# A change to a kernel

A Trainium2 kernel in raw Bass. Each change is traced through the code before it is run; then its result is given, and at the end why.

## The inputs

From the reference program:

~~~python
D_MODEL = 1024
BATCH = 1
SEQ = 512
DEPTH = 4
N_MIXERS = 3
EXPAND = 2
D_INNER = EXPAND * D_MODEL
POOL_WINDOWS = (2, 4, 8, 16)
N_POOL_GROUPS = len(POOL_WINDOWS)
POOL_GROUP = D_INNER // N_POOL_GROUPS
CONV_WIDTH = 3
N_HEADS = 16
QK_NOPE_DIM = 128
QK_ROPE_DIM = 64
V_HEAD_DIM = D_INNER // N_HEADS
Q_LORA_RANK = 384
KV_LORA_RANK = 256
MLA_IN_DIM = Q_LORA_RANK + KV_LORA_RANK + QK_ROPE_DIM + D_INNER
ATTN_SCALE = (QK_NOPE_DIM + QK_ROPE_DIM) ** -0.5
ROPE_BASE = 10000.0
Q_BLOCK = 128
NORM_EPS = 1e-6
MAX_POS_OFFSET = 1024
N_POOL = (DEPTH + 2) // 3
N_CONV = (DEPTH + 1) // 3
N_MLA = DEPTH // 3
DEPTH_2 = 1
HEAD_DIM = 64
SWA_HEADS = 4
SWA_KV_HEADS = 2
SWA_WINDOW = 128
SWA_BLOCK = 128
MOBA_HEADS = 4
MOBA_BLOCK = 256
MOBA_TOPK = 3
MOBA_QCHUNK = 64
DN_HEADS = 4
DN_HEAD_DIM = 128
DN_CONV = 4
DN_CHUNK = 64
D_FF = 2816
FFN_CONV = 3
NEG_INF = -1e30
SWA_Q = SWA_HEADS * HEAD_DIM
SWA_KV = SWA_KV_HEADS * HEAD_DIM
MOBA_W = MOBA_HEADS * HEAD_DIM
def setup_inputs(seed=0):
    out = dict(first_inputs(seed))
    for name, value in second_inputs(seed + 1).items():
        if name != "x":
            out[name + "_2"] = value
    return out
def setup_inputs(seed=0):
    import zlib
    import numpy as np
    out = dict(_drawn_inputs(seed))
    spreads = {}
    factors = {'mla_norm': 8.0,
     'mla_q_norm': 8.0,
     'mla_kv_norm': 8.0,
     'swa_sinks_2': 64.0,
     'ffn_conv_b_2': 3.436}
    for name, (base, spread) in spreads.items():
        noise = np.random.default_rng([zlib.crc32(name.encode()), seed]).standard_normal(out[name].shape)
        drawn = base * np.exp(spread * noise) if base else spread * noise
        out[name] = __import__('jax').numpy.asarray(drawn.astype(out[name].dtype))
    for name, factor in factors.items():
        out[name] = (out[name] * factor).astype(out[name].dtype)
    return out
~~~

## The kernel

This version passes the check below. Parts that the changes do not touch are left out, as marked.

~~~python
import concourse.bass as bass
import concourse.mybir as mybir
from contextlib import ExitStack
F32 = mybir.dt.float32
F32R = mybir.dt.float32r
I32 = mybir.dt.int32
ALU = mybir.AluOpType
ACT = mybir.ActivationFunctionType
AX = mybir.AxisListType
P = 128
S = 512
D = 1024
DI = 2048
DT = D // P
IT = DI // P
# ... lines 16 to 33 left out
RING = 4
BANKS = 4
PHASES = ("pool0", "conv", "mla", "pool1", "mixer", "ffn")
PARAMS = {}
# ... lines 38 to 46 left out
CONSTS = {}
_at = 0
for _name, _n in (("ident", P), ("swap", P), ("causal", P), ("poolfix", 4 * PAD), ("freq", 2), ("phase", 2),
                  ("eps", 1), ("eps2", 1)):
    CONSTS[_name] = _at
    _at += _n
NCONSTS = _at
# ... lines 54 to 93 left out
        self.made = 0
# ... lines 95 to 101 left out
OUT_ORDER = (0, 1, 2, 4, 5, 6, 7, 3)
BIASES = 8
HEADS = range(4)
CHUNKS = S // CHUNK
PAIRS = 2 * CHUNKS
EARLY_OUT = 3
SPARE_BANK = 0
LN2 = 0.6931471805599453
FIRST_Z = "z1"
LAST_Z = "z3"
RESIDUAL_ON_PE = (0, 1, 3, 5, 6)
LOG_AND_EXP = "natural_log_exp_and_others"
def mixer_steps():
    def each(*names):
# ... lines 116 to 125 stand in the diff
        dve += (each(f"e{l + 1}") if l < LEVELS - 1 else []) + each(f"xt{l}")
        act += each(f"yc{l}") + ([("fill", 2 * l - 2), ("fill", 2 * l - 1)] if l <= BIASES // 2 else [])
    pe += [("s", 0)] + each("wh") + each("wt") + each("u") + [("s", 1), ("av", 0), ("av", 1), ("o", 0), ("su", 0), ("av", 2), ("av", 3)]
    act += each("nw") + [("avc", 0), ("avc", 1), ("ex", 0), ("oc", 0), ("avc", 2), ("avc", 3), ("ex", 1)]
    dve += [("mx", 0)] + each("uc") + [("mx", 1), ("st", 0), ("rs", 0)]
    def turned(k):
        pe.append(("t", k))
        act.append(("pc", k))
    def valued(k):
        if k >= 0:
            pe.append(("pv", k))
            act.append(("mc", k))
    for c in range(1, CHUNKS):
        a, b = 2 * c, 2 * c + 1
# ... lines 140 to 162 left out
    dve += [("rs", PAIRS - 1), "scaled"] + each("on")
# ... lines 164 to 184 left out
def program(nc, x_in, stream, params_in, consts_in, consts2_in, pos_in, out, phases):
    ctx = ExitStack()
    with ctx:
        def sb(name, shape, dt=F32, on=ctx):
            return on.enter_context(nc.sbuf_tensor(name, shape, dt))
# ... lines 190 to 192 left out
        consts = sb("consts_sb", [P, NCONSTS])
        ones = sb("ones", [P, P])
        small = sb("small", [P, 16])
        gain_both = sb("gain_both", [P, DT])
        warm = sb("warm", [P, 1])
        x = sb("x_res", [P, DT, S])
        late = ExitStack()
        x_mat = sb("x_mat", [P, 4, 4, CHUNK], F32, late)
        y_mat = sb("y_mat", [P, 4, 4, CHUNK], F32, late)
        e_mat = sb("e_mat", [P, 4, 4, CHUNK], F32, late)
        eg = sb("eg", [P, 4, 4, P], F32, late)
        sb("behind_eg", [P, 4, 4, CHUNK], F32, late)
        v_tok = sb("v_tok", [P, 4, 3, P], F32, late)
        late.close()
        late = ExitStack()
        probs = sb("probs", [P, 3, 2, S], F32, late)
        osq = sb("osq", [P, 2, 4, P], F32, late)
        probs_t = sb("probs_t", [P, 2, 2, S], F32, late)
        late.close()
        late = ExitStack()
        v_heads = sb("v_heads", [P, 2, 4, S], F32, late)
        pr = sb("pr", [P, 2, 2, S], F32, late)
        pt = sb("pt", [P, 2, 2, S], F32, late)
        late.close()
        xh = sb("xh", [P, DT, S], F32R)
        xl = sb("xl", [P, DT, S], F32R)
        w_stage = sb("w_stage", [P, RING, S])
        w_hi = sb("w_hi", [P, RING, S], F32R)
        w_lo = sb("w_lo", [P, RING, S], F32R)
        stat_over = ExitStack()
        bias_b = sb("bias_b", [P, 4, S], F32, stat_over)
        stat_over.close()
        stat_over = ExitStack()
        q_rope = sb("q_rope", [P, 2, S], F32R, stat_over)
        k_rope_h = sb("k_rope_h", [P, S], F32R, stat_over)
        k_rope_l = sb("k_rope_l", [P, S], F32R, stat_over)
        stat_over.close()
        rstd = sb("rstd", [P, S])
        std = sb("std", [P, S])
        sq = sb("sq", [P, 2, S])
# ... lines 233 to 237 left out
        spare = ExitStack()
        act_l = sb("act_l", [P, FT, S], F32R, spare)
        act_h = sb("act_h", [P, FT, S], F32R, spare)
        zone = ExitStack()
# ... lines 242 to 244 left out
        zone.close()
        zone = ExitStack()
# ... lines 247 to 251 left out
        zone.close()
        zone = ExitStack()
# ... lines 254 to 256 left out
        zone.close()
        spare.close()
        over = ExitStack()
# ... lines 260 to 271 left out
        zs = sb("zs", [P, IT, S], F32, over)
        lat_l = sb("lat_l", [P, 5, S], F32R, over)
        q_sin = sb("q_sin", [P, S], F32, over)
        qn = sb("qn", [P, 2, 2, S], F32, over)
        kn = sb("kn", [P, 2, 2, S], F32, over)
        qr = sb("qr", [P, 2, S], F32, over)
        sn = sb("sn", [P, S], F32, over)
        og = sb("og", [P, 2, S], F32, over)
        over.close()
        over = ExitStack()
        mixed = sb("mixed", [P, DT, S], F32, over)
        kb, decay = mixed[:, 0:4, :], mixed[:, 4:8, :]
        zc = sb("zc", [P, 4, S], F32, over)
        qf = sb("qf", [P, 4, S], F32, over)
        a_q = sb("a_q", [P, 2, S], F32, over)
        raw = sb("raw", [P, S], F32, over)
        rows = sb("rows", [P, S], F32, over)
# ... lines 289 to 294 stand in the diff
        b_q = sb("b_q", [P, 2, S], F32, over)
        b_k = sb("b_k", [P, 2, S], F32, over)
        xt = sb("xt", [P, 4, 4, CHUNK], F32, over)
        sb("behind_xt", [P, 4, 4, CHUNK], F32, over)
        squares_over = ExitStack()
        squares8 = sb("squares8", [P, 8, S], F32, squares_over)
# ... lines 301 to 306 stand in the diff
        cpad = sb("cpad", [P, 4 + S], F32, over)
        cols = sb("cols", [P, 4, 68], F32, over)
        ceg = sb("ceg", [P, 4, 4], F32, over)
        cbe = sb("cbe", [P, 4, 4], F32, over)
        ckd = sb("ckd", [P, 4, 4], F32, over)
        absy = std
        bias_a = cy.rearrange("p a (h k) -> p (a h) k", k=2 * P)
        egl = sb("egl", [P, 4, 8], F32, over)
        soft = sb("soft", [P, 2, 3, 2], F32, over)
        nega = sb("nega", [P, 1], F32, over)
        less_sinks = sb("less_sinks", [P, 4], F32, over)
        over.close()
        proj = ctx.enter_context(nc.psum_tensor("proj", [P, BANKS, S], F32))
# ... lines 320 to 378 left out
        mix_pe, mix_dve, mix_act = sem("mix_pe"), sem("mix_dve"), sem("mix_act")
        PE_STEP, DVE_STEP, ACT_STEP = (Steps(names) for names in mixer_steps())
# ... lines 381 to 384 left out
        def level(l):
            return consts2[:, l * CHUNK:l * CHUNK + CHUNK].unsqueeze(1).broadcast_to([P, 4, CHUNK])
        def head_bank(h, i):
            return (aux if i == 0 else proj)[:, h, :]
# ... lines 389 to 392 left out
        def lower_of(h):
            return compact(kb[:, h, :])
        def within_of(h):
            return compact(kf[:, h, :])
# ... lines 397 to 418 left out
        def par(name, f):
            at = f + PARAMS[name]
            return params[:, bass.ds(at, 1)]
        def con(name, n=1, at=0):
            return consts[:, CONSTS[name] + at:CONSTS[name] + at + n]
# ... lines 424 to 445 left out
        def stat(kind, qb):
            at = 4 * kind + 2 * (qb % 2)
            return small[:, at:at + 2]
# ... lines 449 to 481 left out
        def _(pool):
            pool.memset(ones[:, :], 1.0).then_inc(stage_free, RING)
            def lo(i, s, first):
                pool.wait_ge(hi_done, i * RING + (first + s + 1))
                at = (first + s) % RING
                pool.tensor_tensor(w_lo[:, at, :], w_stage[:, at, :], w_hi[:, at, :].bitcast(F32),
                                   ALU.subtract).then_inc(stage_free, 1)
# ... lines 489 to 516 left out
            for k in range(PAIRS - 1):
                w = pair_of(k)[3]
                pool.wait_ge(mix_dve, DVE_STEP["rs", k])
# ... lines 520 to 523 left out
                if k % 4 == 3 or k == PAIRS - 2:
                    blk = min(k // 4, 3)
                    pool.wait_ge(mix_act, ACT_STEP["osq", blk])
# ... lines 527 to 530 left out
        def _(pe):
# ... lines 532 to 534 left out
            def products(bank, blocks, rhs, first_wait=None, hold=False):
# ... lines 536 to 540 left out
                for b in range(blocks):
# ... lines 542 to 546 left out
                    cols = slice(b % 4 * P, b % 4 * P + P)
                    hi, lo = rhs(b)
                    pe.matmul(o, w_hi[:, slot, cols], hi, start=(b == 0), stop=False)
                    pe.matmul(o, w_hi[:, slot, cols], lo, start=False, stop=False)
                    mm = pe.matmul(o, w_lo[:, slot, cols], hi, start=False, stop=(b == blocks - 1))
# ... lines 552 to 586 left out
            def stats_with_last_square():
# ... lines 588 to 591 left out
                pe.matmul(aux[:, 0, :], ones[:, :], sq[:, (squares.n - 1) % 2, :], start=False, stop=True).then_inc(stat_done, 1)
            def residual_sums():
                def residual(j):
                    if j >= 3:
                        pe.wait_ge(residual_copied, j - 2)
                    pe.matmul(aux[:, 1 + j % 3, :], con("ident", P), x[:, RESIDUAL_ON_PE[j], :], start=True, stop=False)
                for j in range(3):
                    residual(j)
                for j, f in enumerate(RESIDUAL_ON_PE):
# ... lines 601 to 603 left out
                    pe.matmul(aux[:, 1 + j % 3, :], con("ident", P), y[:, f, :], start=False, stop=True).then_inc(residual_made, 1)
# ... lines 605 to 611 left out
            def latent_attention():
# ... lines 613 to 629 left out
                def up(stationary_blocks, latent, at=0):
# ... lines 631 to 637 left out
                    for b in range(stationary_blocks):
                        cols, k = slice((at + b) * P, (at + b + 1) * P), latent + b
                        pe.matmul(o, w_hi[:, slot, cols], lat_h[:, k, :], start=(b == 0), stop=False)
                        pe.matmul(o, w_hi[:, slot, cols], lat_l[:, k, :], start=False, stop=False)
                        mm = pe.matmul(o, w_lo[:, slot, cols], lat_h[:, k, :], start=False, stop=(b == stationary_blocks - 1))
# ... lines 643 to 685 left out
                def turn(p, qb):
                    for h in (1, 0):
                        pe.wait_ge(probs2_done if h else probs_done, 4 * p + qb + 1)
                        for kb in range(qb + 1):
                            keys = slice(kb * P, kb * P + P)
                            mm = pe.transpose(score_banks(qb, S)[:, h, keys], pr[:, qb % 2, h, keys], con("ident", P))
                    mm.then_inc(turned, 1)
                def values(p, qb):
# ... lines 694 to 700 left out
                    for h in range(2):
                        of_head = slice((2 * (p % 2) + h) * P, (2 * (p % 2) + h) * P + P)
                        for kb in range(qb + 1):
                            mm = pe.matmul(proj[:, h, qb * P:qb * P + P], v_heads[:, p // 2 % 2, kb, of_head],
                                           pt[:, qb % 2, h, kb * P:kb * P + P], start=(kb == 0), stop=(kb == qb))
                    mm.then_inc(pv_done, 1)
                def out_blocks(first, n):
                    o, slot = proj[:, tile.n % BANKS, :], unit.n % RING
                    for b in range(first, first + n):
# ... lines 710 to 713 left out
                        cols = slice(b % 4 * P, b % 4 * P + P)
                        pe.matmul(o, w_hi[:, slot, cols], act_h[:, b, :], start=(b == 0), stop=False)
                        pe.matmul(o, w_hi[:, slot, cols], act_l[:, b, :], start=False, stop=False)
                        mm = pe.matmul(o, w_lo[:, slot, cols], act_h[:, b, :], start=False, stop=(b == IT - 1))
# ... lines 718 to 763 left out
                out_blocks(4, 4)
                scores(p, 3)
                values(p, 1)
                turn(p, 2)
                out_blocks(8, 4)
                values(p, 2)
                turn(p, 3)
                out_blocks(12, 2)
                values(p, 3)
                out_blocks(14, 2)
                tile.up()
                for t in range(DT - 1):
                    products(tile.n % BANKS, IT, of_act)
            def made(ins, name):
# ... lines 778 to 785 stand in the diff
                    if turn:
                        mm = pe.transpose(o, moving(blk), con("ident", P))
                    else:
                        mm = pe.matmul(o, stationary(blk), moving(blk), start=True, stop=True)
                return mm
            def per_chunk(h, b, stationary, moving):
                for blk in range(4):
                    for r in (0, CHUNK):
                        mm = pe.matmul(compact(head_bank(h, b))[r:r + CHUNK, blk, :], stationary(blk, r), moving(blk, r),
                                       start=True, stop=True)
                return mm
            def ident_of(blk, r):
                at = CONSTS["ident"] + r
                return consts[r:r + CHUNK, at:at + CHUNK]
# ... lines 800 to 806 left out
            def delta_products():
                for h in HEADS:
                    pe.wait_ge(heads_in, 4 + 2 * (h + 1))
                    made(pe.matmul(head_bank(h, 0), ones[:, :], squares8[:, h, :], start=True, stop=True), ("ssk", h))
                tiles(5)
                for h in HEADS:
                    pe.wait_ge(heads_in, 12 + 2 * (h + 1))
                    pe.wait_ge(mix_act, ACT_STEP["sk", h])
                    made(pe.matmul(head_bank(h, 0), ones[:, :], squares8[:, 4 + h, :], start=True, stop=True), ("ssq", h))
                tiles(1)
                pe.wait_ge(mix_dve, DVE_STEP["g"])
                pe.wait_ge(mix_act, ACT_STEP["sq", 3])
                for blk in range(4):
                    mm = pe.transpose(head_bank(0, 0)[:, blk * 68:blk * 68 + 68], rows[0:68, blk * P:blk * P + P],
                                      consts[0:68, CONSTS["ident"]:CONSTS["ident"] + 68])
                made(mm, "rowt")
# ... lines 823 to 829 stand in the diff
                    pe.wait_ge(mix_dve, DVE_STEP["kb", h])
                    for r in (0, CHUNK):
                        at = CONSTS["ident"] + 32 + h
                        mm = pe.matmul(compact(head_bank(h, 0))[r:r + CHUNK, :, :],
                                       consts[0:64, at:at + 1].broadcast_to([64, CHUNK]),
                                       rows[0:64, :].rearrange("p (b r k) -> p b r k", r=2, k=CHUNK)[:, :, r // CHUNK, :],
                                       start=True, stop=True)
                    made(mm, ("bg", h))
                tiles(1)
                for h in HEADS:
                    pe.wait_ge(mix_act, ACT_STEP["edt", h])
                    made(per_block(h, 0, None, lambda blk: vf[:, h, blk * P:blk * P + P], turn=True), ("vt", h))
                tiles(1)
                for h in HEADS:
                    pe.wait_ge(mix_act, ACT_STEP["vb", h])
                    made(per_block(h, 0, None, lambda blk: kf[:, h, blk * P:blk * P + P], turn=True), ("kt", h))
                tiles(1)
                for h in HEADS:
                    pe.wait_ge(mix_act, ACT_STEP["kd", h])
                    made(per_chunk(h, 0, tokens_of(kf, h), tokens_of(kb, h)), ("g1", h))
                tiles(1)
                for h in HEADS:
                    pe.wait_ge(mix_dve, DVE_STEP["lt", h])
                    made(per_chunk(h, 0, tokens_of(kf, h), tokens_of(qf, h)), ("g2", h))
                tiles(1)
            def inverse():
                for h in HEADS:
                    pe.wait_ge(mix_dve, DVE_STEP["at", h])
# ... lines 858 to 861 left out
                for l in range(1, LEVELS):
                    for h in HEADS:
                        if l == 1:
                            pe.wait_ge(mix_act, ACT_STEP["xc", h])
                            pe.wait_ge(mix_dve, DVE_STEP["qd", h])
                        else:
                            pe.wait_ge(mix_dve, DVE_STEP[f"xt{l - 1}", h])
                        made(per_chunk(h, 1, chunk_of(e_mat, h), chunk_of(x_mat, h)), (f"y{l}", h))
                    for h in HEADS:
                        pe.wait_ge(mix_act, ACT_STEP[f"yc{l}", h])
# ... lines 872 to 876 left out
                for half in range(2):
                    for first in (0, 2):
                        pair = ((first, CHUNK * half), (first + 1, CHUNK - CHUNK * half))
                        for h, r in pair:
                            if half:
                                pe.wait_ge(mix_pe, PE_STEP["wh", first + 1])
                            else:
                                pe.wait_ge(mix_dve, DVE_STEP[f"xt{LEVELS - 1}", h])
                        for blk in range(4):
                            for h, r in pair:
                                mm = pe.matmul(head_bank(h, 0)[:, blk * P + r:blk * P + r + CHUNK],
# ... lines 888 to 891 left out
                for h in HEADS:
                    if h >= 2:
                        pe.wait_ge(mix_act, ACT_STEP["nw", h - 2])
# ... lines 895 to 899 left out
            def attend(k):
                _, qb, first, w = pair_of(k)
                tl = k // 4
                if k == 1:
                    pe.wait_ge(mix_dve, DVE_STEP["uc", 1])
                if k >= 2:
                    pe.wait_ge(mix_act, ACT_STEP["ex", k - 2])
                if k % 2 == 0 and k >= 6:
                    pe.wait_ge(mix_act, ACT_STEP["mc", k - 5])
# ... lines 909 to 914 left out
            def new_values(c):
                r = CHUNK * (c % 2)
                toks = slice(c * CHUNK, c * CHUNK + CHUNK)
                pe.wait_ge(mix_dve, DVE_STEP["st", c - 1])
# ... lines 919 to 922 left out
            def output_and_update(c, last_value):
                blk, r = c // 2, CHUNK * (c % 2)
                toks = slice(c * CHUNK, c * CHUNK + CHUNK)
                if c:
                    pe.wait_ge(mix_act, ACT_STEP["oc", c - 1] if last_value < 0 else
                               max(ACT_STEP["oc", c - 1], ACT_STEP["mc", last_value]))
# ... lines 929 to 931 left out
                    pe.wait_ge(mix_dve, DVE_STEP["vn", c])
                else:
                    pe.wait_ge(mix_dve, DVE_STEP["uc", 3])
# ... lines 935 to 945 left out
            def turn_values_in(blk):
                if blk < 2:
                    pe.wait_ge(mix_act, ACT_STEP["nw", 2 + blk])
                else:
                    pe.wait_ge(mix_act, ACT_STEP["avc", blk - 2])
                for i, v in enumerate((a_kv[:, 1, :], b_v[:, 0, :], b_v[:, 1, :])):
                    mm = pe.transpose(aux[:, 2 + blk % 2, i * P:i * P + P], v[:, blk * P:blk * P + P], con("ident", P))
                made(mm, ("av", blk))
            def turn(k):
                w = pair_of(k)[3]
                pe.wait_ge(mix_act, ACT_STEP["pc", k - 1] if k else ACT_STEP["avc", 3])
                if k < PAIRS - 1:
                    pe.wait_ge(pair_scaled, k + 1)
                else:
                    pe.wait_ge(mix_dve, DVE_STEP["scaled"])
                for t in range(2):
                    for kb_ in range(w // P):
                        mm = pe.transpose(aux[:, 2 + t, kb_ * P:kb_ * P + P],
                                          probs[:, k % 3, t, kb_ * P:kb_ * P + P], con("ident", P))
                made(mm, ("t", k))
            def values(k, outputs_read):
# ... lines 967 to 969 left out
                if among_scores(k):
                    pe.wait_ge(mix_act, max(ACT_STEP["pc", k], ACT_STEP["ex", k + 3]))
                else:
                    pe.wait_ge(mix_act, max(ACT_STEP["pc", k], ACT_STEP["oc", outputs_read]))
                    if k:
                        pe.wait_ge(mix_act, ACT_STEP["mc", k - 2 if among_scores(k - 1) else k - 1])
                for kb_ in range(w // P):
                    for t, head in enumerate(pair_heads(tl)):
                        at = 64 * t if tl < 2 else P + 64 * head
                        mm = pe.matmul(values_bank(k)[64 * t:64 * t + 64, :],
                                       v_tok[:, first // P + kb_, at // P, at % P:at % P + 64],
# ... lines 981 to 983 left out
            def output_sums(blk):
                pe.wait_ge(mix_act, ACT_STEP["osq", blk] if blk < 2 else max(ACT_STEP["osq", blk], ACT_STEP["nl", blk - 2]))
                made(pe.matmul(norm_bank(blk), ones[:, :], squares_of(blk), start=True, stop=True), ("ns", blk))
            def hybrid_mixer():
# ... lines 988 to 1006 left out
                pe.wait_ge(mix_act, max(ACT_STEP["ex", PAIRS - 2], ACT_STEP["mc", PAIRS - 5]))
                pe.wait_ge(mix_dve, DVE_STEP["vn", CHUNKS - 1])
                output_sums(0)
                output_sums(1)
                pe.wait_ge(mix_act, ACT_STEP["ex", PAIRS - 1])
# ... lines 1012 to 1026 left out
                pe.wait_ge(mix_act, ACT_STEP["nl", 2])
# ... lines 1028 to 1030 left out
            def out_products(k):
                pe.wait_ge(al_done, al.n + k + 1)
                hi, lo = of_mixed(k)
                for t in range(TOGETHER):
# ... lines 1035 to 1037 left out
                    o, slot, cols = proj[:, (tile.n + t) % BANKS, :], unit.n % RING, slice(b % 4 * P, b % 4 * P + P)
                    pe.matmul(o, w_hi[:, slot, cols], hi, start=(k == 0), stop=False)
                    pe.matmul(o, w_hi[:, slot, cols], lo, start=False, stop=False)
                    mm = pe.matmul(o, w_lo[:, slot, cols], hi, start=False, stop=(k == DT - 1))
# ... lines 1042 to 1044 left out
            def together(tiles_of, first_wait, ks):
                pe.wait_ge(taken, tile.now(TOGETHER))
                for k in range(ks):
                    first_wait(k)
                    hi, lo = tiles_of(k)
                    for t in range(TOGETHER):
# ... lines 1051 to 1053 left out
                        o, slot, cols = proj[:, (tile.n + t) % BANKS, :], unit.n % RING, slice(b % 4 * P, b % 4 * P + P)
                        pe.matmul(o, w_hi[:, slot, cols], hi, start=(k == 0), stop=False)
                        pe.matmul(o, w_hi[:, slot, cols], lo, start=False, stop=False)
                        mm = pe.matmul(o, w_lo[:, slot, cols], hi, start=False, stop=(k == ks - 1))
# ... lines 1058 to 1097 left out
        def _(act):
# ... lines 1099 to 1101 left out
            def his(n):
                for _ in range(n):
# ... lines 1104 to 1110 left out
                    act.activation(w_hi[:, u % RING, :], w_stage[:, u % RING, :], ACT.Copy).then_inc(hi_done, 1)
                    unit.up()
            def square(of, gain=1.0):
                if sqs.n > 1:
                    act.wait_ge(ssum_done, sqs.now() - 1)
                act.activation(sq[:, sqs.n % 2, :], of, ACT.Square, scale=gain).then_inc(sq_done, 1)
# ... lines 1117 to 1183 left out
            def operand(slot, wait, value):
                act.wait_ge(wait, value)
                act.activation(act_h[:, slot, :], prod[:, :], ACT.Copy).then_inc(ah_done, 1)
            def latent_attention():
# ... lines 1188 to 1206 left out
                for t in range(IT):
# ... lines 1208 to 1210 left out
                    act.activation(zs[:, t, :], zs[:, t, :], ACT.Silu).then_inc(silu_done, 1)
# ... lines 1212 to 1216 left out
                    if t == 14:
                        act.wait_ge(k_rot_done, 1)
                        act.activation(k_rope_h[:, :], k_rot[:, :], ACT.Copy).then_inc(k_rope_hi, 1)
                assert unit.n == attention_unit + 4
                v_tiles = iter([j for j, (kind, _, _) in enumerate(UP_TILES) if kind == "v"])
                def take_v(quad, blk):
                    j = next(v_tiles)
                    up_ready(act, j, attention_unit)
                    act.activation(v_heads[:, quad % 2, blk, :], up_bank(j), ACT.Copy).then_inc(v_taken, 1)
# ... lines 1226 to 1234 left out
                def copy_turned(p, qb):
# ... lines 1236 to 1239 left out
                    act.activation(pt[:, qb % 2, :, 0:w], score_banks(qb, w), ACT.Copy).then_inc(pt_done, 1)
                def rope_hi(p):
                    act.wait_ge(up_taken, 6 * p + 5)
                    for h in range(2):
                        half = slice(64 * h, 64 * h + 64)
                        act.activation(q_rope[half, h, :], qr[half, p % 2, :], ACT.Copy).then_inc(q_rope_hi, 1)
                def heads_hi(p):
                    for h in range(2):
                        act.wait_ge(og_done, 2 * p + h + 1)
                        act.activation(act_h[:, 2 * p + h, :], og[:, h, :], ACT.Copy).then_inc(ah_done, 1)
# ... lines 1250 to 1283 left out
            def hybrid_mixer():
                act.dma_start(consts2[:, :], consts2_in).then_inc(consts2_loaded, 16)
                ins, convs = Count(), Count()
                def made(i, name):
                    i.then_inc(mix_act, 1)
                    act.wait_ge(mix_act, ACT_STEP.next(name))
                made(act.activation(nega[32:36, :], params[32:36, PARAMS["a_log"]:PARAMS["a_log"] + 1], ACT.Exp), "nega")
                made(act.activation(nega[32:36, :], nega[32:36, :], ACT.Copy, scale=-1.0), "minus")
# ... lines 1292 to 1299 left out
                def front_tile(i):
                    kind, h = FRONT[i][0], int(FRONT[i][1]) if FRONT[i] != "ba" else 0
                    if kind == "z":
                        act.wait_ge(taken, tile.now() - 1 + BANKS)
                        made(act.activation(zc[:, h, :], zc[:, h, :], ACT.Silu), ("zs", h))
                    elif kind == "v":
                        conv_tile(vf[:, h, :])
                    elif kind == "k":
                        conv_tile(kf[:, h, :], squares8[:, h, :])
                    elif kind == "q":
                        conv_tile(qf[:, h, :], squares8[:, 4 + h, :])
                for i in range(len(FRONT)):
                    his(FIRST_HIS[i] if i < len(FIRST_HIS) else 2)
                    tile.up()
                    if i:
                        front_tile(i - 1)
                tile.up()
                front_tile(len(FRONT) - 1)
                tile.n -= 1
                def his_of(tiles):
                    his(2 * tiles)
                    tile.up(tiles)
                act.wait_ge(mix_dve, DVE_STEP["ydt"])
                made(act.activation(raw[0:4, :], raw[0:4, :], ACT.Tanh, scale=0.5), "tanh")
                made(act.activation(absy[32:36, :], absy[32:36, :], ACT.Tanh, scale=0.5), "e1")
# ... lines 1325 to 1330 stand in the diff
                his_of(1)
# ... lines 1332 to 1337 stand in the diff
                act.wait_ge(mix_dve, DVE_STEP["cols"])
                made(act.activation(ceg[:, :, :], cols[:, :, 32:36], ACT.Exp), "cexp")
                for h in HEADS:
                    made(act.activation(squares8[:, 4 + h, :], squares8[:, 4 + h, :], ACT.Exp, scale=-0.5), ("rq", h))
                his_of(1)
                act.wait_ge(mix_dve, DVE_STEP["cd"])
                made(act.activation(ckd[:, :, :], ckd[:, :, :], ACT.Exp), "ckd")
                his_of(1)
                for h in HEADS:
                    act.wait_ge(mix_dve, DVE_STEP["dt", h])
                    made(act.activation(decay_of(h), decay_of(h), ACT.Exp), ("edt", h))
                his_of(1)
                for h in HEADS:
                    act.wait_ge(mix_pe, PE_STEP["vt", h])
                    for blk in range(4):
                        ins = act.activation(vbeta[:, h, blk, :], head_bank(h, 0)[:, blk * P:blk * P + P], ACT.Copy,
                                             scale=cols[:, blk, h:h + 1])
                    made(ins, ("vb", h))
                his_of(1)
                for h in HEADS:
                    act.wait_ge(mix_dve, DVE_STEP["kbe", h])
                    for blk in range(4):
                        ins = act.activation(kdec[:, h, blk, :], head_bank(h, 0)[:, blk * P:blk * P + P], ACT.Copy,
                                             scale=ckd[:, blk, h:h + 1])
                    made(ins, ("kd", h))
                his_of(3)
                for h in HEADS:
                    act.wait_ge(mix_pe, PE_STEP["x1", h])
                    made(act.activation(x_mat[:, h, :, :], compact(head_bank(h, 0)), ACT.Copy), ("xc", h))
                for h in HEADS:
                    act.wait_ge(mix_pe, PE_STEP["bg2", h])
                    made(act.activation(egl[:, h, :], head_bank(h, 1)[:, CHUNK - 1::CHUNK], ACT.Exp), ("egl", h))
                    made(act.activation(eg[:, h, :, :], blocks_of(head_bank(h, 1)), ACT.Exp), ("eg", h))
                for l in range(1, LEVELS):
                    for h in HEADS:
                        act.wait_ge(mix_pe, PE_STEP[f"y{l}", h])
                        made(act.activation(y_mat[:, h, :, :], compact(head_bank(h, 1)), ACT.Copy), (f"yc{l}", h))
                    if l == 1:
                        act.wait_ge(consts2_loaded, 16)
                        act.wait_ge(mix_dve, DVE_STEP["e1", 3])
                    for i in range(2 * l - 2, 2 * l) if l <= BIASES // 2 else ():
# ... lines 1379 to 1382 left out
                        made(act.activation(to, dist, ACT.Copy, scale=-slope), ("fill", i))
                for h in HEADS:
                    act.wait_ge(mix_pe, PE_STEP["wt", h])
                    made(act.activation(vf[:, h, :], head_bank(h, 0), ACT.Copy, scale=-1.0), ("nw", h))
                def values_in(blk):
                    act.wait_ge(mix_pe, PE_STEP["av", blk])
                    made(act.activation(v_tok[:, blk, :, :], blocks_of(aux[:, 2 + blk % 2, 0:3 * P]), ACT.Copy), ("avc", blk))
                def exponentials(k):
                    tl, w = k // 4, pair_of(k)[3]
                    act.wait_ge(mix_dve, DVE_STEP["mx", k])
# ... lines 1393 to 1403 left out
                def turned(k):
                    w = pair_of(k)[3]
                    act.wait_ge(mix_pe, PE_STEP["t", k])
                    made(act.activation(probs_t[:, k % 2, :, 0:w], aux[:, 2:4, 0:w], ACT.Copy), ("pc", k))
                def outputs_in(c):
                    act.wait_ge(mix_pe, PE_STEP["o", c])
                    made(act.activation(mixed[:, 4:8, c * CHUNK:c * CHUNK + CHUNK],
                                        aux[:, 1, 0:4 * CHUNK].rearrange("p (h k) -> p h k", k=CHUNK), ACT.Copy), ("oc", c))
                def valued(k):
# ... lines 1413 to 1416 left out
                    made(act.activation(mixed[:, tl, qb * P:qb * P + P], values_bank(k), ACT.Copy), ("mc", k))
                    if qb == 3 and tl < 3:
                        hi_of_mixed(tl)
                def hi_of_mixed(k):
                    act.activation(act_h[:, k, :], mixed[:, k, :], ACT.Copy).then_inc(ah_done, 1)
# ... lines 1422 to 1457 left out
                act.wait_ge(mix_dve, DVE_STEP["on", 3])
# ... lines 1459 to 1469 left out
            for f in range(DT):
# ... lines 1471 to 1474 left out
                if f == 4:
                    act.dma_start(params[:, DT:], params_in[:, DT:]).then_inc(consts_loaded, 16)
                    act.dma_start(consts[:, :], consts_in).then_inc(consts_loaded, 16)
# ... lines 1478 to 1483 left out
            for n, ph in enumerate(phases):
# ... lines 1485 to 1525 left out
                if ph == "ffn":
                    def gated(f, ahead_of_gate=2, ahead_of_product=2):
                        his(ahead_of_gate)
                        for t, at in enumerate((f, f + FT)):
                            act.wait_ge(taken, tile.up() + BANKS)
                            act.activation(yg[:, t, :], gpad[:, t, 0:S], ACT.Identity, bias=par("ffn_conv_b", at),
                                           scale=par("ffn_conv_w", at)).then_inc(tap_done, 1)
# ... lines 1533 to 1545 left out
                    for j, f in enumerate(RESIDUAL_ON_PE):
                        act.wait_ge(residual_made, j + 1)
                        act.activation(x[:, f, :], aux[:, 1 + j % 3, :], ACT.Copy).then_inc(residual_copied, 1)
        @block.vector
        def _(dve):
# ... lines 1551 to 1562 left out
            def add_square(total=ssum):
                dve.wait_ge(sq_done, sqs.up())
                dve.tensor_tensor(total[:, :], total[:, :], sq[:, (sqs.n - 1) % 2, :], ALU.add).then_inc(ssum_done, 1)
# ... lines 1566 to 1572 left out
            def operand_lo(f, gain, twice=False):
                dve.wait_ge(xh_done, hs.up())
                dve.scalar_tensor_tensor(xl[:, f, :], x[:, f, :], gain_both[:, bass.ds(f, 1)] if twice else par(gain, f),
                                         xh[:, f, :].bitcast(F32), ALU.mult, ALU.subtract).then_inc(xl_done, 1)
# ... lines 1577 to 1646 left out
            def rest(slot):
                als.up()
                dve.wait_ge(ah_done, als.now())
                dve.tensor_tensor(act_l[:, slot, :], prod[:, :], act_h[:, slot, :].bitcast(F32),
                                  ALU.subtract).then_inc(al_done, 1)
# ... lines 1652 to 1665 left out
            def latent_attention():
                for t in range(5):
# ... lines 1668 to 1670 left out
                    if t == 3:
                        dve.tensor_copy(total[:, :], sq[:, (sqs.n - 1) % 2, :]).then_inc(ssum_done, 1)
                    else:
                        dve.tensor_tensor(total[:, :], total[:, :], sq[:, (sqs.n - 1) % 2, :], ALU.add).then_inc(ssum_done, 1)
# ... lines 1675 to 1687 left out
                for f in range(5):
                    gain_f = par("q_norm", f) if f < 3 else par("kv_norm", f - 3)
                    dve.wait_ge(lath_done, f + 1)
                    dve.scalar_tensor_tensor(lat_l[:, f, :], lat[:, f, :], gain_f, lat_h[:, f, :].bitcast(F32),
                                             ALU.mult, ALU.subtract).then_inc(lat_done, 1)
                for t in range(IT):
                    take(dve.tensor_tensor(zs[:, t, :], bank(2), rstd[:, :], ALU.mult))
# ... lines 1695 to 1705 left out
                    if t == 15:
                        dve.wait_ge(k_rope_hi, 1)
                        dve.tensor_tensor(k_rope_l[:, :], k_rot[:, :], k_rope_h[:, :].bitcast(F32),
                                          ALU.subtract).then_inc(k_rope_lo, 1)
# ... lines 1710 to 1726 left out
                def rope_lo(p):
                    dve.wait_ge(q_rope_hi, 2 * p + 2)
                    for h in range(2):
                        mine, other = slice(64 * h, 64 * h + 64), slice(64 - 64 * h, 128 - 64 * h)
                        dve.tensor_tensor(q_rope[other, h, :], qr[mine, p % 2, :], q_rope[mine, h, :].bitcast(F32),
                                          ALU.subtract).then_inc(q_rope_lo, 1)
                def take_k(p, h):
                    took(dve.tensor_copy(kn[:, p % 2, h, :], next_up()))
                def row_max(p, qb):
# ... lines 1736 to 1738 left out
                    link(dve.tensor_tensor(diagonal, diagonal, con("causal", P).unsqueeze(1).broadcast_to([P, 2, P]), ALU.add))
# ... lines 1740 to 1750 left out
                def gated_heads(p):
                    dve.wait_ge(pv_done, 4 * p + 4)
                    for h in range(2):
                        dve.tensor_tensor(og[:, h, :], proj[:, h, :], zs[:, 2 * p + h, :], ALU.mult).then_inc(og_done, 1)
                    dve.wait_ge(og_done, 2 * p + 2)
                def heads_lo(p):
                    for h in range(2):
                        als.up()
                        dve.wait_ge(ah_done, als.now())
                        dve.tensor_tensor(act_l[:, 2 * p + h, :], og[:, h, :], act_h[:, 2 * p + h, :].bitcast(F32),
                                          ALU.subtract).then_inc(al_done, 1)
# ... lines 1762 to 1800 left out
            def hybrid_mixer():
# ... lines 1802 to 1817 left out
                def made(ins, name):
                    ins.then_inc(mix_dve, 1)
                    dve.wait_ge(mix_dve, DVE_STEP.next(name))
# ... lines 1821 to 1823 left out
                for name in FRONT:
                    if name == "ba":
# ... lines 1826 to 1828 left out
                        made(dve.scalar_tensor_tensor(absy[32:36, :], raw[32:36, :], -1.0, raw[32:36, :], ALU.mult, ALU.max), "ydt")
                        link(dve.tensor_scalar(less_sinks[:, :], params[:, PARAMS["sinks"]:PARAMS["sinks"] + 4], -1.0, None,
                                               ALU.mult))
                    elif name[0] == "z":
# ... lines 1833 to 1837 left out
                        if name == FIRST_Z:
                            link(dve.memset(rows[:, :], 0.0))
# ... lines 1840 to 1848 left out
                def normed(to, h, lengths, name, step):
                    dve.wait_ge(mix_act, ACT_STEP[step, h])
# ... lines 1851 to 1853 left out
                        made(dve.tensor_tensor(to[:, h, :], to[:, h, :], lengths, ALU.mult), (name, h))
                def norm_key(h):
                    normed(kf, h, squares8[:, h, :], "kf", "rk")
                def norm_query(h):
                    normed(qf, h, squares8[:, 4 + h, :], "qf", "rq")
                take_tile()
                dve.wait_ge(mix_act, ACT_STEP["tanh"])
                made(dve.tensor_scalar(rows[0:4, :], raw[0:4, :], 0.5, 0.5, ALU.mult, ALU.add), "beta")
                for f in range(4, DT):
                    scaled_x(f)
                dve.wait_ge(mix_act, ACT_STEP["ln"])
                link(dve.scalar_tensor_tensor(raw[32:36, :], raw[32:36, :], 0.0, absy[32:36, :], ALU.max, ALU.subtract))
                link(dve.tensor_scalar(raw[32:36, :], raw[32:36, :], LN2, nega[32:36, :], ALU.add, ALU.mult))
                link(dve.tensor_tensor_scan(rows[32:36, :], reset[32:36, :], raw[32:36, :], 0.0, ALU.mult, ALU.add))
# ... lines 1868 to 1873 stand in the diff
                norm_key(0)
                norm_key(1)
                take_tile()
                norm_key(2)
                norm_key(3)
                dve.wait_ge(mix_act, ACT_STEP["cexp"])
                link(dve.tensor_tensor(cbe[:, :, :], cols[:, :, 0:4], ceg[:, :, :], ALU.mult))
                made(dve.tensor_tensor(ckd[:, :, :], cols[:, :, 64:68], cols[:, :, 32:36], ALU.subtract), "cd")
                for h in HEADS:
                    dve.wait_ge(mix_pe, PE_STEP["bb", h])
                    made(dve.tensor_tensor(kb[:, h, :], kf[:, h, :], head_bank(h, 0), ALU.mult), ("kb", h))
                take_tile()
                norm_query(0)
                norm_query(1)
                dve.wait_ge(consts2_loaded, 16)
                mask_t = consts2[:, CONSTS2["mask_t"]:CONSTS2["mask_t"] + CHUNK].unsqueeze(1).broadcast_to([P, 4, CHUNK])
                ident_c = consts2[:, CONSTS2["ident_c"]:CONSTS2["ident_c"] + CHUNK].unsqueeze(1).broadcast_to([P, 4, CHUNK])
                for h in HEADS:
                    dve.wait_ge(mix_pe, PE_STEP["bg", h])
                    link(dve.tensor_tensor(decay_of(h), compact(head_bank(h, 0)),
                                           cols[:, :, 32 + h:33 + h].broadcast_to([P, 4, CHUNK]), ALU.subtract))
# ... lines 1895 to 1899 left out
                for h in HEADS:
                    dve.wait_ge(mix_pe, PE_STEP["kt", h])
                    for blk in range(4):
                        ins = dve.tensor_scalar(vf[:, h, blk * P:blk * P + P], head_bank(h, 0)[:, blk * P:blk * P + P],
# ... lines 1904 to 1906 left out
                for h in HEADS:
                    dve.wait_ge(mix_pe, PE_STEP["g1", h])
                    made(dve.tensor_tensor(lower_of(h), compact(head_bank(h, 0)), decay_of(h), ALU.mult), ("lt", h))
# ... lines 1910 to 1912 left out
                for h in HEADS:
                    dve.wait_ge(mix_pe, PE_STEP["g2", h])
                    made(dve.tensor_tensor(within_of(h), compact(head_bank(h, 0)), decay_of(h), ALU.mult), ("at", h))
                take_tile()
                for h in HEADS:
                    made(dve.tensor_tensor(e_mat[:, h, :, :], lower_of(h), level(1), ALU.mult), ("e1", h))
                for h in HEADS:
                    dve.wait_ge(mix_act, ACT_STEP["eg", h])
                    made(dve.tensor_tensor(blocks_of(qf[:, h, :]), blocks_of(qf[:, h, :]), eg[:, h, :, :], ALU.mult), ("qd", h))
                for l in range(1, LEVELS):
# ... lines 1923 to 1926 left out
                    for h in HEADS:
                        dve.wait_ge(mix_pe, PE_STEP[f"p{l}", h])
                        if l < LEVELS - 1:
                            link(dve.tensor_tensor(x_mat[:, h, :, :], x_mat[:, h, :, :], compact(head_bank(h, 1)),
                                                   ALU.subtract))
                        made(dve.tensor_tensor(xt[:, h, :, :], xt[:, h, :, :], compact(head_bank(h, 0)),
                                               ALU.subtract), (f"xt{l}", h))
                dve.wait_ge(std_done, stds.n)
                def scale_of(k):
                    sums = soft[:, k % 2, 1, :]
                    dve.wait_ge(mix_act, ACT_STEP["ex", k])
# ... lines 1938 to 1949 left out
                def lo_of_mixed(k):
                    als.up()
                    dve.wait_ge(ah_done, als.now())
                    dve.tensor_tensor(act_l[:, k, :], mixed[:, k, :], act_h[:, k, :].bitcast(F32),
                                      ALU.subtract).then_inc(al_done, 1)
                dve.wait_ge(mix_act, ACT_STEP["fill", BIASES - 1])
# ... lines 1956 to 1991 left out
                for blk in range(4):
                    toks = slice(blk * P, blk * P + P)
                    dve.wait_ge(mix_act, ACT_STEP["nr", blk])
# ... lines 1995 to 2011 left out
            for n, ph in enumerate(phases):
# ... lines 2013 to 2016 left out
                if ph.startswith("pool"):
                    link(dve.memset(upad[:, :, 0:PAD], 0.0))
                    for g, w in enumerate(WINDOWS):
                        for t in range(4):
                            u = upad[:, t % 2, :]
                            take(dve.tensor_tensor(u[:, PAD:PAD + S], bank(2), rstd[:, :], ALU.mult))
                            link(dve.tensor_tensor_scan(wsum[:, :], u[:, PAD:PAD + S], u[:, PAD - w:PAD - w + S],
                                                        0.0, ALU.add, ALU.subtract))
                            link(dve.tensor_tensor(wsum[:, 0:PAD], wsum[:, 0:PAD], con("poolfix", PAD, PAD * g),
                                                   ALU.mult))
                            dve.scalar_tensor_tensor(prod[:, :], wsum[:, :], 1.0 / w, u[:, PAD:PAD + S],
                                                     ALU.mult, ALU.subtract).then_inc(prod_done, 1)
# ... lines 2029 to 2096 left out
def weight_blocks(a, phase):
    import numpy as np
    out = []
    def tile(w, cols, pad=None):
        ks = w.shape[0] // P
        for k in range(ks):
            out.append(w[k * P:(k + 1) * P, cols:cols + P])
# ... lines 2104 to 2187 left out
def pack(a, phases):
# ... lines 2189 to 2194 left out
    def put(name, v, at=0):
        v = np.asarray(v).reshape(-1, P).T
        params[:, PARAMS[name] + at:PARAMS[name] + at + v.shape[1]] = v
# ... lines 2198 to 2208 left out
    consts = np.zeros((P, NCONSTS), np.float32)
    p, c = np.arange(P)[:, None], np.arange(P)[None, :]
    consts[:, CONSTS["ident"]:CONSTS["ident"] + P] = p == c
    consts[:, CONSTS["swap"]:CONSTS["swap"] + P] = (p // 64 == c // 64) & (p % 64 == (c + 32) % 64)
    consts[:, CONSTS["causal"]:CONSTS["causal"] + P] = np.where(c <= p, 0.0, -1e30)
    for g, w in enumerate(WINDOWS):
        t = np.arange(PAD)
        consts[:, CONSTS["poolfix"] + g * PAD:CONSTS["poolfix"] + (g + 1) * PAD] = w / np.minimum(t + 1, w)
# ... lines 2217 to 2219 left out
    consts[:, CONSTS["freq"]], consts[:, CONSTS["phase"]] = inv, np.float32(np.pi / 2)
    consts[:, CONSTS["freq"] + 1] = np.where(i % 64 < 32, inv, -inv)
    consts[:, CONSTS["eps"]] = EPS
    consts[:, CONSTS["eps2"]] = EPS * EPS
# ... lines 2224 to 2234 left out
    return {
        "consts2": c2,
        "x": np.ascontiguousarray(a["x"].reshape(S, DT, P).transpose(2, 1, 0)),
        "stream": stream, "params": params, "consts": consts,
        "pos": np.ascontiguousarray(np.broadcast_to(a["positions"].reshape(1, S), (P, S))),
    }
def kernel(**inputs):
# ... lines 2242 to 2250 left out
    program(nc, aps["x"], aps["stream"], aps["params"], aps["consts"], aps["consts2"], aps["pos"], out, PHASES)
    r = run_bass_kernel_spmd(nc, [arrays], core_ids=[0])
    return np.ascontiguousarray(r.results[0]["out"].transpose(2, 1, 0)).reshape(1, S, D)
~~~

## The check

Each version is built for the chip and then run in the instruction-level simulator with its race detector on. The run must end, and the outputs must be finite and agree with the reference within bounds. A version can fail by a data race, a semaphore race, a deadlock, NaN or inf, wrong values, a read of memory that it has not written, or a refusal by the build. The simulator fills memory that was never written with NaN and refuses most reads of bytes that still belong to an earlier tile.

## Change 1, to the kernel above

~~~diff
--- before.py
+++ after.py
@@ -116,10 +116,10 @@
         return [(n, h) for h in HEADS for n in names]
     pe = each("ssk") + each("ssq") + ["rowt"] + each("bb") + each("bg") + each("vt") + each("kt") + each("g1") + each("g2")
     pe += each("x1") + each("bg2")
-    dve = ["ydt", "beta", "g", "cols"] + each("kf") + ["cd"] + each("kb")
+    dve = ["ydt", "beta", "g", "rl", "cols"] + each("kf") + ["cd"] + each("kb")
     dve += [("qf", 0), ("qf", 1)] + each("dt") + [("qf", 2), ("qf", 3)] + each("kbe") + each("lt", "xt0") + each("at")
     dve += each("e1") + each("qd")
-    act = ["nega", "minus"] + each("zs") + ["tanh", "e1", "ln"] + each("sk") + each("sq") + each("rk") + ["cexp"] + each("rq") + ["ckd"]
+    act = ["nega", "minus"] + each("zs") + ["tanh", "e1", "ln"] + [("hot", 0), ("hot", 1)] + each("sk") + each("sq") + ["rh"] + each("rk") + ["cexp"] + each("rq") + ["ckd"]
     act += each("edt") + each("vb") + each("kd") + each("xc") + each("egl", "eg")
     for l in range(1, LEVELS):
         pe += each(f"y{l}") + each(f"p{l}")
@@ -289,6 +289,10 @@
         a_kv = sb("a_kv", [P, 2, S], F32, over)
         b_v = sb("b_v", [P, 2, S], F32, over)
         reset = sb("reset", [P, S], F32, over)
+        rows_over = ExitStack()
+        rows_h = sb("rows_h", [P, S], F32R, rows_over)
+        rows_l = sb("rows_l", [P, S], F32R, rows_over)
+        rows_over.close()
         cy = sb("cy", [P, 2, S], F32, over)
         kf = sb("kf", [P, 4, S], F32, over)
         vf = sb("vf", [P, 4, S], F32, over)
@@ -301,6 +305,9 @@
         squares_over.close()
         vbeta = sb("vbeta", [P, 4, 4, P], F32, over)
         kdec = sb("kdec", [P, 4, 4, P], F32, over)
+        hot_over = ExitStack()
+        hot = sb("hot", [P, 2, 4, P], F32R, hot_over)
+        hot_over.close()
         state = sb("state", [P, 4, P], F32, over)
         vnew = sb("vnew", [P, S], F32, over)
         consts2 = sb("consts2_sb", [P, NCONSTS2], F32, over)
@@ -778,8 +785,9 @@
                 ins.then_inc(mix_pe, 1)
                 PE_STEP.next(name)
             def spread_row(h, b, row):
-                return pe.matmul(head_bank(h, b), consts[0:64, CONSTS["ident"] + row:CONSTS["ident"] + row + 1]
-                                 .broadcast_to([64, P]), rows[0:64, :], start=True, stop=True)
+                one = hot[0:64, row // 32, row % 32, :]
+                pe.matmul(head_bank(h, b), one, rows_h[0:64, :], start=True, stop=False)
+                return pe.matmul(head_bank(h, b), one, rows_l[0:64, :], start=False, stop=True)
             def per_block(h, b, stationary, moving, turn=False):
                 for blk in range(4):
                     o = blocks_of(head_bank(h, b))[:, blk, :]
@@ -823,7 +831,8 @@
                 tiles(1)
                 for h in HEADS:
                     if h == 0:
-                        pe.wait_ge(mix_dve, DVE_STEP["cols"])
+                        pe.wait_ge(mix_act, ACT_STEP["hot", 1])
+                        pe.wait_ge(mix_dve, max(DVE_STEP["rl"], DVE_STEP["cols"]))
                     made(spread_row(h, 0, h), ("bb", h))
                 tiles(1)
                 for h in HEADS:
@@ -1325,6 +1334,10 @@
                 his_of(1)
                 act.preload_act_table_set(LOG_AND_EXP)
                 made(act.activation(absy[32:36, :], absy[32:36, :], ACT.Ln, bias=ones[32:36, 0:1]), "ln")
+                for i in range(2):
+                    at = CONSTS["ident"] + 32 * i
+                    made(act.activation(hot[0:64, i, :, :], consts[0:64, at:at + 4].unsqueeze(2).broadcast_to([64, 4, P]), ACT.Copy),
+                         ("hot", i))
                 for h in HEADS:
                     act.wait_ge(mix_pe, PE_STEP["ssk", h])
                     made(act.activation(squares8[:, h, :], head_bank(h, 0), ACT.Ln, bias=con("eps")), ("sk", h))
@@ -1332,6 +1345,8 @@
                 for h in HEADS:
                     act.wait_ge(mix_pe, PE_STEP["ssq", h])
                     made(act.activation(squares8[:, 4 + h, :], head_bank(h, 0), ACT.Ln, bias=con("eps")), ("sq", h))
+                act.wait_ge(mix_dve, DVE_STEP["g"])
+                made(act.activation(rows_h[0:64, :], rows[0:64, :], ACT.Copy), "rh")
                 for h in HEADS:
                     made(act.activation(squares8[:, h, :], squares8[:, h, :], ACT.Exp, scale=-0.5), ("rk", h))
                 his_of(1)
@@ -1868,6 +1883,8 @@
                 made(dve.tensor_copy(rows[64:68, :].rearrange("p (c k) -> p c k", k=CHUNK),
                                      rows[32:36, CHUNK - 1::CHUNK].unsqueeze(2).broadcast_to([4, CHUNKS, CHUNK])), "g")
                 take_tile()
+                dve.wait_ge(mix_act, ACT_STEP["rh"])
+                made(dve.tensor_tensor(rows_l[0:64, :], rows[0:64, :], rows_h[0:64, :].bitcast(F32), ALU.subtract), "rl")
                 take_tile()
                 dve.wait_ge(mix_pe, PE_STEP["rowt"])
                 made(dve.tensor_copy(cols[:, :, :], head_bank(0, 0)[:, 0:4 * 68].rearrange("p (b k) -> p b k", k=68)), "cols")
~~~

### Trace

1. The hunks, in order.
   - `mixer_steps`: `dve` gains "rl" between "g" and "cols". `act` gains ("hot",0), ("hot",1) after "ln" and "rh" after the "sq" group.
   - Allocation: `rows_h` and `rows_l` in a scope closed just before `cy`.
   - Allocation: `hot` in a scope closed just before `state`.
   - `spread_row`: one F32 matmul becomes two F32R matmuls into `head_bank(h, b)`.
   - PE, first "bb": waits on ("hot",1) and on max("rl","cols").
   - ACT: two copies from `consts` into `hot`, after "ln".
   - ACT: wait "g", then copy `rows` to `rows_h` as "rh".
   - DVE: wait "rh", then write `rows_l` as "rl", between two `take_tile()` calls.

2. Step counting. ACT code issues "ln", then hot 0 and 1, sk 0..3, `his_of(1)`, sq 0..3, rh, rk 0..3, "cexp". The list is "ln", hot 0, hot 1, sk, sq, "rh", rk, "cexp": the same. DVE code issues "g", "rl", "cols" and then kf; the list agrees. The `made` helpers wait for their own step, so each semaphore value names one completed instruction. Later values come from the same tables, so every other wait shifts with them.

3. Footprints. `rows_h` is 512 x 4 = 2048 B and `rows_l` the same, 4096 B together. `cy` is 2 x 512 x 4 = 4096 B. After the scope closes, `cy` takes the same start: `rows_h` lies on `cy[:,0]` and `rows_l` on `cy[:,1]`. `hot` is 2 x 4 x 128 x 4 = 4096 B. `state` is 4 x 128 x 4 = 2048 B and `vnew` 2048 B, so `hot` ends exactly where `consts2` begins. This matters because `consts2` is filled by DMA at the head of the mixer; no byte of it is touched. The stack's high mark does not grow.

4. Does a convolution still use `cy` when "rh" writes it? The q tiles are the last `conv_tile` users that the product sums need: PE waits `heads_in` 12 + 2*(h+1), 20 for h = 3, before ("ssq",3). ACT waits `PE_STEP["ssq", h]` through h = 3 before "rh". Value 20 covers v, k and q tiles, and `FRONT`'s z tiles use `zc`. The "rh" write is thus behind every convolution, and "rl" on DVE is behind "rh". The lines inside `conv_tile` are left out, but the squares that ssq multiplies come out of them.

5. When is `cy` next written? `bias_a` is `cy`, filled by ACT's ("fill", i), the first at l = 1 after ("yc1", 3), which waits PE's ("y1", 3). The last reader of `rows_h` and `rows_l` is the bg2 group, whose steps precede the y1 group in `pe`. ACT also waits each ("bg2", h) itself before "egl". The overlap is ordered.

6. Who writes `state` and `vnew` early? PE's list has o 0 and su 0 before `new_values(c)`, which waits ("st", c-1). For c = 0, `output_and_update` waits ("uc",3), not a "vn" step. The first state step, ("st",0), sits after the uc steps, long after qd. ("qd", h) waits ACT ("eg", h), which waits ("bg2", h). So `hot` is fully read before `state` or `vnew` receives data at those steps. An initial memset in the left-out mixer head cannot be seen; nothing printed requires one, since chunk 0 consumes no `new_values`.

7. Is something from an earlier phase live under `hot`? Sum in the `over` scope: mixed 16, zc 8, qf 8, a_q 4, raw 2, rows 2, a_kv 4, b_v 4, reset 2, cy 4, kf 8, vf 8, b_q 4, b_k 4, xt 4, behind_xt 4 = 86 KiB. vbeta and kdec add 16, so `hot` is 102 to 106 KiB. The printed buffers of the MLA scope sum to 70 KiB, but the lines ahead of them in that scope are left out, so where it ends cannot be read off. `act_h`, if based at the same start, covers 44 to 88 KiB. `squares8` at 86 to 102 is written even earlier in the mixer by ACT. Earlier phases are passed through by the whole front.

8. Contents. `hot[p, i, j, :]` copies `consts[p, ident + 32*i + j]`, which is 1 only at p = 32*i + j. Row h = 3: `row // 32` = 0, `row % 32` = 3, selecting partition 3. Row 32 + h for bg2: index 1, h, selecting partition 35. The output is [128, 512] from K = 64: the chosen row on every partition. `rows_h + rows_l` restores the value nearly to fp32, as the weight split does. The first matmul has `start=True`, the second `start=False, stop=True`, same bank and columns, adjacent, so the second adds as the Trainium skill states for PSUM written bits.

9. Unwritten bytes? `rows_h[0:64]` comes from `rows[0:64]`. `rows` gets a full memset at `FIRST_Z`, then 0:4 by "beta" and 32:36 by the scan, both before "g". `rows_l[0:64]` covers the partitions read. `hot[0:64]` covers both halves. Rows multiplied by zero are finite.

10. Legality. The F32R tiles are written with F32R outputs by ACT and DVE, as `w_hi` and `xl` are. Both matmul operands are F32R. The DVE subtraction has both inputs in SBUF starting at partition 0, so the different-quadrant hazard in the Trainium skill's VectorE page does not arise. ACT copies at partition 0. `ACT.Copy` is present in every table set, so the preloaded log/exp set serves it.

11. Can the new waits form a cycle? ACT at "rh" needs DVE "g", which needs "ln", earlier on ACT. DVE at "rl" needs "rh", hence ssq on PE. PE reaches ssq after `tiles(5)`; the next `tiles(1)` stands after ssq. DVE makes two post-front takes before its "rh" wait: one ahead of "beta", one after "g". The postponed third take frees only a bank wanted four tiles later, and PE needs no such take to finish ssq. The weight halves for the tile between ssq and rowt come from ACT's `his_of(1)` after rk, past "rh". "g" precedes that tile's take, so it does not depend on it. PE's rowt already needed "g" and ("sq",3). `scaled_x(f)` is left out, but it was already ahead of "g". No cycle appears.

12. PE's first bb wait: "rl" is less than "cols", so max gives "cols". That also covers `head_bank(0, 0)` being read by the cols copy before bb overwrites it. "rh" is covered through "rl", and `hot` by its own wait. For bg2 nothing newer is needed, since the PE already passed these waits.

13. Forecast: no fault is found. The riskiest new access is `rows_h`/`rows_l` on `cy`. It is closed in front by ("ssq",3) with `heads_in` 20, and behind by ("bg2", h) and ("y1", 3) ahead of ("fill", 0). What remains is any early use of `state`, `vnew` or `cy` in left-out lines. The version should pass.

Verdict before the run: it passes the check (chance of passing: 86 in 100).

### Result

The version passed the check.

## Why change 1 passed

A near version failed with a data race:

~~~text
RaceCondition: Single-core race (core 0)
WRITE(hot) without proper synchronization with prior op READ(xh) which is PE instruction #6908, but this WRITE is only synchronized with PE instructions through #6893.
Prior Instruction I-5049 :  PE Matmult out=[dt.float32@proj_set:[[2048, 128], [1, 512]]] in=[dt.float32r@xh_set+2048:[[4096, 128], [1, 512]], dt.float32r@w_lo_set+1536:[[2048, 128], [1, 128]]] start_tensor_calc=False stop_tensor_calc=False tile_size=(128, 128) tile_position=(0, 0) 
[cut]
~~~

From that version to this one:

~~~diff
--- before.py
+++ after.py
@@ -211,10 +211,4 @@
         late.close()
         late = ExitStack()
-        sb("ahead_of_rows", [P, 2, S], F32, late)
-        rows_h = sb("rows_h", [P, S], F32R, late)
-        rows_l = sb("rows_l", [P, S], F32R, late)
-        hot = sb("hot", [P, 2, 4, P], F32R, late)
-        late.close()
-        late = ExitStack()
         v_heads = sb("v_heads", [P, 2, 4, S], F32, late)
         pr = sb("pr", [P, 2, 2, S], F32, late)
@@ -296,4 +290,8 @@
         b_v = sb("b_v", [P, 2, S], F32, over)
         reset = sb("reset", [P, S], F32, over)
+        rows_over = ExitStack()
+        rows_h = sb("rows_h", [P, S], F32R, rows_over)
+        rows_l = sb("rows_l", [P, S], F32R, rows_over)
+        rows_over.close()
         cy = sb("cy", [P, 2, S], F32, over)
         kf = sb("kf", [P, 4, S], F32, over)
@@ -308,4 +306,7 @@
         vbeta = sb("vbeta", [P, 4, 4, P], F32, over)
         kdec = sb("kdec", [P, 4, 4, P], F32, over)
+        hot_over = ExitStack()
+        hot = sb("hot", [P, 2, 4, P], F32R, hot_over)
+        hot_over.close()
         state = sb("state", [P, 4, P], F32, over)
         vnew = sb("vnew", [P, S], F32, over)
~~~

The fragile access is ACT's write of `hot`. After "ln", `made(act.activation(hot[0:64, i, :, :], ...` runs with no PE wait of its own, while PE may still be multiplying `xh` for projection tiles. The placement makes this safe: `hot = sb("hot", [P, 2, 4, P], F32R, hot_over)` takes the 4096 bytes of `state` and `vnew`. The lines that use them are left out, but the steps whose names point to them ("st", "vn") come after the last reads of `hot`: ACT's "eg" waits for "bg2", "qd" waits for "eg", and "st" follows.

In the near version `hot` stood in a `late` scope that starts where `xh` starts. Before it lay 4096 bytes of `ahead_of_rows` and 2048 each of `rows_h` and `rows_l`, so `hot` began 8192 bytes in. That is `xh` slice 4 (2048 bytes per slice), and the message's read is `xh_set+2048`, element 2048 = 4 x 512. ACT was ordered with PE only through #6893, and the reading matmul is #6908.

The deciding rule, from the code and the message: an overlay needs a wait or an explicit drain covering the earlier reads and writes of the bytes beneath it, here PE's reads of `xh`. `rows_h` and `rows_l` also left `xh`; whether they raced there is not run. They now lie on `cy`, written after `PE_STEP["ssq", h]` and before the fills.

On a chip. No chip run of this version is shown, and a pass in the simulator leaves that open.

The trace in hindsight. Steps 3, 6 and 7 decided it: they place `hot` on `state` and `vnew`, 102 to 106 KiB into the scope, and put their uses after "bg2". Step 7 asks whether an earlier phase is live under `hot`, but no step lists the PE reads that may be in flight when ACT writes it; step 13 ranked `cy` as riskiest, whereas the near version failed on `hot`. Step 2 is false where it says that the `made` helpers wait for their own step: those of ACT and DVE do, but PE's only does `ins.then_inc(mix_pe, 1)` and `PE_STEP.next(name)`. Nor does a value always name one instruction, since ("vb", h) closes four activations. The forecast does not rest on either point.

Step 4 rests on left-out `heads_in` increments and `conv_tile`. Step 5 rests on the left-out fill targets and "bg2" products. Step 7's "Earlier phases are passed through by the whole front" and step 11's matching of tiles to `his_of` calls are guesses. The pass settles, for the simulator only, the doubts about early use of `state`, `vnew` or `cy` and about a wait cycle.

To carry over. When a change overlays a new scratch buffer on existing SBUF bytes, list the other engines' reads of those bytes still in flight at its first write, and match each with a wait the writer has passed. A buffer such as `xh`, read for every input projection tile, needs that wait most.
